# A change to a kernel

A Trainium2 kernel in Tile. Each change is traced through the code before it is run; then its result is given, and at the end why.

## The reference

~~~python
import numpy as np
def setup_inputs():
    m, k, n = 4096, 4096, 4096
    return {
        "a": np.random.randn(m, k).astype(np.float32),
        "b": np.random.randn(k, n).astype(np.float32),
    }
def reference(a: np.ndarray, b: np.ndarray) -> np.ndarray:
    x = np.matmul(a, b)
    return 0.5 * x * (1 + np.tanh(np.sqrt(2 / np.pi) * (x + 0.044715 * x**3)))
import ml_dtypes as _ml_dtypes
import numpy as _np
_setup_inputs, _reference = setup_inputs, reference
def setup_inputs():
    def given(v):
        return v.astype(_np.float32) if getattr(v, "dtype", None) == _np.float64 else v
    return {name: given(v) for name, v in _setup_inputs().items()}
def reference(**inputs):
    out = _reference(**inputs)
    one = not isinstance(out, (tuple, list))
    got = [_np.asarray(v).astype(t) for v, t in zip([out] if one else out, ['float32'])]
    return got[0] if one else tuple(got)
import numpy as _np_drawn
_drawn = setup_inputs
def setup_inputs():
    _np_drawn.random.seed(234168313)
    return _drawn()
~~~

## The kernel

This version passes the check below.

~~~python
from contextlib import ExitStack
import concourse.bass as bass
import concourse.tile as tile
from concourse import mybir
from concourse._compat import with_exitstack
F32 = mybir.dt.float32
F16 = mybir.dt.float16
BF16 = mybir.dt.bfloat16
U32 = mybir.dt.uint32
I32 = mybir.dt.int32
ACT = mybir.ActivationFunctionType
ALU = mybir.AluOpType
AX = mybir.AxisListType
P = 128
Q = 32
NC = 512
KC = 1024
NJ = KC // P
RUN = KC // 4
RT = 4
TM = RT * P
AHEAD = 2
PRODUCTS = [
    ("Y", "11", ("12", "22", 1)),
    ("X", ("11", "12", -1), "22"),
    ("X", ("12", "22", -1), ("21", "22", 1)),
    ("X", ("11", "22", -1), ("11", "22", -1)),
    ("X", "22", ("21", "11", 1)),
    ("Y", ("22", "21", -1), "11"),
    ("Y", ("21", "11", -1), ("11", "12", 1)),
]
NP = len(PRODUCTS)
QPH = 4
SQUARE_MAX = 2.0**26
A_LOW, A_RATIO = 2.0**-8, 16.0
B_LOW, B_RATIO = 2.0**-13, 64.0
TOTAL_MAX = 2.0**60
def general_path(tc, a, b, out):
    nc = tc.nc
    M, K = a.shape
    _, N = b.shape
    NCHK = K // KC
    a_v = a.rearrange("(x mm) (c g r) -> c g mm x r", mm=Q, g=4, r=RUN)
    b_v = b.rearrange("(c p j) n -> c p j n", p=P, j=NJ)
    with ExitStack() as ctx:
        pool = ctx.enter_context(tc.tile_pool(name="gen", bufs=2))
        psum_pool = ctx.enter_context(tc.tile_pool(name="gps", bufs=2, space=bass.MemoryType.PSUM))
        with tc.For_i(0, N, NC) as n0:
            bc = pool.tile([P, NCHK, NJ, NC], BF16, name="gB", tag="gB")
            for c in range(NCHK):
                nc.gpsimd.dma_start(out=bc[:, c, :, :], in_=b_v[c, :, :, bass.ds(n0, NC)])
            for t in range(M // P):
                at = pool.tile([P, NCHK, NJ, P], BF16, name="gA", tag="gA")
                for c in range(NCHK):
                    s = pool.tile([P, 4, RUN], BF16, name="gS", tag="gS")
                    for g in range(4):
                        nc.gpsimd.dma_start(
                            out=s[g * Q : (g + 1) * Q, :, :], in_=a_v[c, g, :, 4 * t : 4 * t + 4, :]
                        )
                    nc.vector.transpose(
                        at[:, c, :, :].rearrange("p j (mb q) -> p j mb q", q=Q),
                        s.rearrange("p mb (q j) -> p j mb q", j=NJ),
                    )
                acc = psum_pool.tile([P, NC], F32, name="gacc", tag="gacc")
                for c in range(NCHK):
                    for j in range(NJ):
                        nc.tensor.matmul(
                            acc[:, :], at[:, c, j, :], bc[:, c, j, :],
                            start=(c == 0 and j == 0), stop=(c == NCHK - 1 and j == NJ - 1),
                        )
                y = pool.tile([P, NC], F32, name="gy", tag="gy")
                nc.scalar.activation(y[:, :], acc[:, :], ACT.Gelu_apprx_tanh)
                nc.sync.dma_start(out=out[t * P : (t + 1) * P, bass.ds(n0, NC)], in_=y[:, :])
@with_exitstack
def half_path(
    ctx: ExitStack,
    tc: tile.TileContext,
    a: bass.AP,
    b: bass.AP,
    out: bass.AP,
):
    nc = tc.nc
    M, K = a.shape
    _, N = b.shape
    MH, KH, NH = M // 2, K // 2, N // 2
    NMB = MH // TM
    NNB = NH // NC
    CH = KH // KC
    pool = ctx.enter_context(tc.tile_pool(name="sb", bufs=1))
    psum_pool = ctx.enter_context(tc.tile_pool(name="psum", bufs=1, space=bass.MemoryType.PSUM))
    dram_pool = ctx.enter_context(tc.tile_pool(name="dram", bufs=1, space=bass.MemoryType.DRAM))
    n_seg = M * K // (P * RUN)
    stat_a = pool.tile([P, n_seg], F32, name="stat_a", tag="stat_a")
    stat_b = pool.tile([P, 3, 2 * NNB], F32, name="stat_b", tag="stat_b")
    segments = iter(range(n_seg))
    checks = iter(range(2 * NNB))
    a_v = a.rearrange("(x mm) (c g r) -> c g mm x r", mm=Q, g=4, r=RUN)
    b_v = b.rearrange("(c p j) n -> c p j n", p=P, j=NJ)
    a_tiles, b_tiles = {}, {}
    a_slot = {"11": 0, "12": 1, "22": 2, "21": 3}
    b_slot = {"12": 0, "22": 1, "21": 2, "11": 3}
    staged = {}
    def load_a(mb, quad, c):
        ih, kh = int(quad[0]) - 1, int(quad[1]) - 1
        x0 = (ih * MH + mb * TM) // Q
        s = pool.tile([P, TM // Q, RUN], F16, name="stage", tag="stage", bufs=2)
        for g in range(4):
            nc.gpsimd.dma_start(
                out=s[g * Q : (g + 1) * Q, :, :],
                in_=a_v[kh * CH + c, g, :, x0 : x0 + TM // Q, :],
            )
        staged[mb, quad, c] = s
    def turn_a(mb, quad, c):
        s = staged.pop((mb, quad, c))
        t = pool.tile([P, NJ // 2, TM * 2], F16, name="aT", tag=f"aT{a_slot[quad]}{c}")
        src = s.bitcast(U32).rearrange("p mb (q jj) -> p jj mb q", q=Q)
        dst = t.bitcast(U32).rearrange("p jj (mb q) -> p jj mb q", q=Q)
        nc.vector.transpose(dst, src)
        a_tiles[mb, quad, c] = t
        for x in range(TM // Q):
            k = next(segments)
            junk = pool.tile([P, RUN], BF16, name="junk", tag="junk")
            nc.scalar.activation(
                junk[:, :], s[:, x, :], ACT.Square, accum_out=stat_a[:, k : k + 1]
            )
    def load_b(nb, quad, c):
        kh, jh = int(quad[0]) - 1, int(quad[1]) - 1
        n0 = jh * NH + nb * NC
        t = pool.tile([P, NJ, NC], F16, name="bR", tag=f"bR{b_slot[quad]}{c}")
        nc.gpsimd.dma_start(out=t[:, :, :], in_=b_v[kh * CH + c, :, :, n0 : n0 + NC])
        b_tiles[nb, quad, c] = t
    def part(tiles, blk, quad, q):
        t = tiles[blk, quad, q // 2].rearrange("p x y -> p (x y)")
        w = 4 * NC
        return t[:, (q % 2) * w : (q % 2 + 1) * w]
    energy, squares = {}, {}
    W = 2 * NC
    def square_b(nb, quad, c, h):
        src = b_tiles[nb, quad, c].rearrange("p x y -> p (x y)")[:, h * W : (h + 1) * W]
        half = quad[1]
        if half not in energy:
            t = energy[half] = pool.tile([P, W], BF16, name="energy", tag=f"energy{half}")
        else:
            t = pool.tile([P, W], BF16, name="square", tag="square", bufs=2)
            squares.setdefault(half, []).append(t)
        nc.scalar.activation(t[:, :], src, ACT.Square)
    def add_squares():
        for half in squares:
            for t in squares[half]:
                tt(energy[half], energy[half], t, ALU.add)
        squares.clear()
    def weigh_b():
        for half in sorted(energy):
            k, t = next(checks), energy[half]
            nc.vector.tensor_tensor(out=t[:, :NC], in0=t[:, :NC], in1=t[:, NC:], op=ALU.add)
            for r, op in enumerate((ALU.max, ALU.min, ALU.add)):
                nc.vector.tensor_reduce(
                    out=stat_b[:, r, k : k + 1], in_=t[:, :NC], axis=AX.X, op=op
                )
        energy.clear()
    def gather():
        s = pool.tile([P, 6], F32, name="seen", tag="seen")
        for r, op in enumerate((ALU.max, ALU.min, ALU.add)):
            nc.vector.tensor_reduce(out=s[:, r : r + 1], in_=stat_a[:, :], axis=AX.X, op=op)
            nc.vector.tensor_reduce(out=s[:, 3 + r : 4 + r], in_=stat_b[:, r, :], axis=AX.X, op=op)
        d = dram_pool.tile([P, 6], F32, name="seen_d", tag="seen_d")
        nc.sync.dma_start(out=d[:, :], in_=s[:, :])
        return d
    def verdict(d):
        row = {}
        for f in (0, 3):
            row[f] = pool.tile([P, W], BF16, name="row", tag=f"energy{1 + f // 3}").bitcast(F32)
            row[f] = row[f][0:1, : 3 * P].rearrange("o (p f) -> o p f", f=3)
            nc.sync.dma_start(
                out=row[f], in_=d.rearrange("(o p) f -> o p f", o=1)[:, :, f : f + 3]
            )
        v = pool.tile([1, 6], F32, name="v", tag="v")
        for r, op in enumerate((ALU.max, ALU.min, ALU.add)):
            for f in (r, 3 + r):
                nc.vector.tensor_reduce(
                    out=v[:, f : f + 1], in_=row[f - r][:, :, r], axis=AX.X, op=op
                )
        ok = pool.tile([1, 9], F32, name="ok", tag="ok")
        k = 0
        for f, low, ratio in ((0, A_LOW, A_RATIO), (3, B_LOW, B_RATIO)):
            for src, bound, op in (
                (f, SQUARE_MAX, ALU.is_le), (f + 1, low, ALU.is_ge), (f + 2, TOTAL_MAX, ALU.is_le)
            ):
                nc.vector.tensor_scalar(
                    out=ok[:, k : k + 1], in0=v[:, src : src + 1], scalar1=bound, scalar2=None, op0=op
                )
                k += 1
            nc.vector.tensor_scalar(
                out=v[:, f + 1 : f + 2], in0=v[:, f + 1 : f + 2], scalar1=ratio, scalar2=None, op0=ALU.mult
            )
            nc.vector.tensor_tensor(
                out=ok[:, k : k + 1], in0=v[:, f : f + 1], in1=v[:, f + 1 : f + 2], op=ALU.is_le
            )
            k += 1
        nc.vector.tensor_reduce(out=ok[:, 8:9], in_=ok[:, 0:8], axis=AX.X, op=ALU.min)
        flag = pool.tile([1, 1], I32, name="flag", tag="flag")
        nc.vector.tensor_copy(out=flag[:, :], in_=ok[:, 8:9])
        return flag
    sums = {}
    def make_sums(mb, nb, s, q):
        _, oa, ob = PRODUCTS[s]
        got = []
        for tiles, blk, o, tag in ((a_tiles, mb, oa, "aS"), (b_tiles, nb, ob, "bS")):
            if isinstance(o, str):
                got.append(part(tiles, blk, o, q))
                continue
            t = pool.tile([P, 4 * NC], F16, name=tag, tag=tag, bufs=AHEAD + 1)
            nc.vector.tensor_tensor(
                out=t[:, :], in0=part(tiles, blk, o[0], q), in1=part(tiles, blk, o[1], q),
                op=ALU.add if o[2] > 0 else ALU.subtract,
            )
            got.append(t)
        sums[mb, nb, s, q] = got
    groups = []
    order = list(range(NNB))
    for mb in range(NMB):
        groups += [(mb, nb) for nb in order]
        order = order[-1:] + order[:-1]
    banks = {}
    post = {}
    def multiply(gi, s, q):
        mb, nb = groups[gi]
        chain = PRODUCTS[s][0]
        first = q == 0 and (s == 0 or s == 1)
        sa, sb = sums.pop((mb, nb, s, q))
        sa = sa.rearrange("p (jj m e) -> p jj m e", jj=2, e=2)
        sb = sb.rearrange("p (kt n) -> p kt n", n=NC)
        for i in range(RT):
            if first:
                par = (gi + (chain == "Y")) % 2
                banks[chain, i] = psum_pool.tile([P, NC], F32, name=f"acc{chain}", tag=f"bank{par}{i}")
            for j in range(4):
                nc.tensor.matmul(
                    banks[chain, i][:, :],
                    sa[:, j // 2, i * P : (i + 1) * P, j % 2],
                    sb[:, j, :],
                    start=first and j == 0,
                    stop=q == QPH - 1 and j == 3,
                    skip_group_check=True,
                )
            if q == QPH - 1:
                settle(gi, s, i)
    def keep(tag, src, bufs):
        t = pool.tile([P, NC], F32, name=tag, tag=tag, bufs=bufs)
        nc.scalar.copy(out=t[:, :], in_=src[:, :])
        return t
    def emit(gi, i, ih, jh, y, src):
        mb, nb = groups[gi]
        nc.scalar.activation(y[:, :], src[:, :], ACT.Gelu_apprx_tanh)
        r0 = ih * MH + mb * TM + i * P
        c0 = jh * NH + nb * NC
        nc.sync.dma_start(out=out[r0 : r0 + P, c0 : c0 + NC], in_=y[:, :])
    def new_y():
        return pool.tile([P, NC], F32, name="y", tag="y", bufs=4)
    def tt(o, x, y, op):
        nc.vector.tensor_tensor(out=o[:, :], in0=x[:, :], in1=y[:, :], op=op)
    def settle(gi, s, i):
        X, Y = banks.get(("X", i)), banks.get(("Y", i))
        if s == 1:
            m5 = keep("m5", X, 2)
            y = new_y()
            tt(y, Y, m5, ALU.subtract)
            emit(gi, i, 0, 1, y, y)
        elif s == 2:
            post["x7", i] = keep("x7", X, RT)
        elif s == 3:
            x1 = post["x1", i] = keep("x1", X, RT)
            x7 = post["x7", i]
            tt(x7, x1, x7, ALU.subtract)
            tt(x1, Y, x1, ALU.subtract)
        elif s == 4:
            y = new_y()
            emit(gi, i, 0, 0, y, X)
            x1 = post["x1", i]
            tt(x1, X, x1, ALU.add)
        elif s == 5:
            y = new_y()
            tt(y, post.pop(("x1", i)), Y, ALU.subtract)
            emit(gi, i, 1, 0, y, y)
        elif s == 6:
            y = new_y()
            tt(y, Y, post.pop(("x7", i)), ALU.add)
            emit(gi, i, 1, 1, y, y)
    before = {}
    def at(gi, s, q, fn, *args):
        before.setdefault((gi * NP + s) * QPH + q, []).append((fn, args))
    def load_and_turn(gi, quad, c):
        load_a(0, quad, c)
        turn_a(0, quad, c)
    first = -AHEAD * QPH
    T0 = -3
    for c in range(CH):
        at(0, 0, T0 + 2 * c, load_a, 0, "11", c)
        at(0, 0, T0 + 2 * c, load_b, 0, "12", c)
        at(0, 0, T0 + 2 * c, load_b, 0, "22", c)
        at(0, 0, T0 + 2 * c, turn_a, 0, "11", c)
    for c in range(CH):
        at(0, 0, c, load_a, 0, "12", c)
        at(0, 0, 1 + 2 * c, turn_a, 0, "12", c)
    for c in range(CH):
        at(0, 0, 2 + c, load_a, 0, "22", c)
        at(0, 0, 2 + c, load_b, 0, "21", c)
        at(0, 1, 1 + 2 * c, turn_a, 0, "22", c)
    for c in range(CH):
        at(0, 1, c, load_b, 0, "11", c)
    for c in range(CH):
        at(0, 1, 2 + c, load_a, 0, "21", c)
        at(0, 2, 1 + 2 * c, turn_a, 0, "21", c)
    nxt_b = {"12": "22", "22": "21", "21": "12", "11": "11"}
    nxt_a = {"11": "12", "12": "22", "22": "11", "21": "21"}
    def move_slots(slots, nxt):
        old = dict(slots)
        for quad in slots:
            slots[quad] = old[nxt[quad]]
    for gi in range(len(groups) - 1):
        (mb, nb), (mb1, nb1) = groups[gi], groups[gi + 1]
        na, nbb = mb1 != mb, nb1 != nb
        if na:
            at(gi, 3, 0, move_slots, a_slot, nxt_a)
        if nbb:
            at(gi, 3, 0, move_slots, b_slot, nxt_b)
        for c in range(CH):
            if nbb:
                at(gi, 3, 2 * c + 1, load_b, nb1, "12", c)
                at(gi, 4, 2 * c + 1, load_b, nb1, "22", c)
                at(gi, 6, 2 * c + 1, load_b, nb1, "21", c)
            if na:
                at(gi, 4, c, load_a, mb1, "11", c)
                at(gi, 5, 2 * c, turn_a, mb1, "11", c)
                at(gi, 5, 2 * c + 1, load_a, mb1, "12", c)
                at(gi, 6, 2 * c, turn_a, mb1, "12", c)
                at(gi, 6, 2 * c + 1, load_a, mb1, "22", c)
                at(gi + 1, 0, 2 * c + 1, turn_a, mb1, "22", c)
                at(gi + 1, 1, c, load_a, mb1, "21", c)
                at(gi + 1, 3 + c, 0, turn_a, mb1, "21", c)
            if nbb:
                at(gi, 6, 2 * c + 1, load_b, nb1, "11", c)
    for mb in range(NMB):
        gi = mb * NNB + 1
        nb = groups[gi][1]
        pieces = [(quad, c, h) for quad in ("22", "12", "21", "11") for c in range(CH) for h in range(NJ // 2)]
        for x, piece in enumerate(pieces):
            n = x // 2 if x < 16 else x - 8
            at(gi, n // QPH, n % QPH, square_b, nb, *piece)
            at(gi, (n + 1) // QPH, (n + 1) % QPH, add_squares)
        at(gi, 6, 2, weigh_b)
    said = {}
    def ask():
        said["seen"] = gather()
    def answer():
        said["flag"] = verdict(said["seen"])
    def read():
        said["value"] = nc.values_load(
            said["flag"][0:1, 0:1], min_val=0, max_val=1,
            skip_runtime_bounds_check_because="a comparison's result",
        )
    at(len(groups) - 2, 0, 0, ask)
    at(len(groups) - 2, 3, 0, answer)
    at(len(groups) - 1, 0, 0, read)
    with tc.manual_schedule():
        steps = [(gi, s, q) for gi in range(len(groups)) for s in range(NP) for q in range(QPH)]
        for n in range(T0, len(steps)):
            for fn, args in before.get(n, ()):
                fn(*args)
            if 0 <= n + AHEAD < len(steps):
                gi, s, q = steps[n + AHEAD]
                make_sums(*groups[gi], s, q)
            if n >= 0:
                multiply(*steps[n])
    return said["value"]
def kernel_body(tc: tile.TileContext, a: bass.AP, b: bass.AP, out: bass.AP):
    stands = half_path(tc, a, b, out)
    with tc.If(stands == 0):
        general_path(tc, a, b, out)
_INS = ['a', 'b']
_OUTS = [((4096, 4096), 'float32')]
def kernel(**inputs):
    import numpy as _np
    import concourse.bacc as _bacc
    import concourse.tile as _tile
    from concourse import mybir as _mybir
    from concourse.bass_utils import run_bass_kernel_spmd as _run
    nc = _bacc.Bacc("TRN2", target_bir_lowering=False, num_devices=1)
    arrays, args = {}, []
    for name in _INS:
        a = _np.ascontiguousarray(inputs[name])
        if a.dtype.kind in "iu":
            a = a.astype(_np.int64)
        arrays[f"in_{name}_dram"] = a
        args.append(nc.dram_tensor(f"in_{name}_dram", a.shape, _mybir.dt.from_np(a.dtype), kind="ExternalInput").ap())
    for i, (shape, dtype) in enumerate(_OUTS):
        dt = _mybir.dt.from_np(_np.dtype(dtype))
        args.append(nc.dram_tensor(f"out_{i}_dram", shape, dt, kind="ExternalOutput").ap())
    with _tile.TileContext(nc) as tc:
        kernel_body(tc, *args)
    r = _run(nc, [arrays], core_ids=[0])
    got = tuple(r.results[0][f"out_{i}_dram"] for i in range(len(_OUTS)))
    return got[0]
~~~

## The check

Each version is built for the chip and then run in the instruction-level simulator with its race detector on. The run must end, and the outputs must be finite and agree with the reference within bounds. A version can fail by a data race, a semaphore race, a deadlock, NaN or inf, wrong values, a read of memory that it has not written, or a refusal by the build. The simulator fills memory that was never written with NaN and refuses most reads of bytes that still belong to an earlier tile. Tile gives a tile its slot at its first write; tiles of one tag take their slots in the order in which the code first writes them, while other ready work may be reordered; a deadlock over slots is found when the kernel is built. The race detector takes semaphore waits and drains, with what follows from them, as order. Queue order serves between TensorE's matmuls and transposes, except in the row-tile case below; on another engine it does not order a compute instruction's write after an earlier compute instruction's read, whatever the distance. It also counts as data races, when nothing orders them, two engines on one PSUM bank and 32-partition quadrant, reads included; two matmuls from different row tiles of one tiling mode into one bank and quadrant; and two Pool instructions in which different Q7 cores both read or both write the same 16 partitions, the cores being counted from each operand's start partition. A wait on an engine's compute instruction covers its earlier compute instructions. Most reads of SBUF or PSUM bytes last written under another tensor's name are refused, padding included.

## Change 1, to the kernel above

~~~diff
--- before.py
+++ after.py
@@ -32,8 +32,8 @@
 NP = len(PRODUCTS)
 QPH = 4
 SQUARE_MAX = 2.0**26
-A_LOW, A_RATIO = 2.0**-8, 16.0
-B_LOW, B_RATIO = 2.0**-13, 64.0
+SQUARE_MIN = 2.0**-6
+RATIO = 4.0
 TOTAL_MAX = 2.0**60
 def general_path(tc, a, b, out):
     nc = tc.nc
@@ -89,13 +89,14 @@
     pool = ctx.enter_context(tc.tile_pool(name="sb", bufs=1))
     psum_pool = ctx.enter_context(tc.tile_pool(name="psum", bufs=1, space=bass.MemoryType.PSUM))
     dram_pool = ctx.enter_context(tc.tile_pool(name="dram", bufs=1, space=bass.MemoryType.DRAM))
-    n_seg = M * K // (P * RUN)
-    stat_a = pool.tile([P, n_seg], F32, name="stat_a", tag="stat_a")
-    stat_b = pool.tile([P, 3, 2 * NNB], F32, name="stat_b", tag="stat_b")
-    segments = iter(range(n_seg))
-    checks = iter(range(2 * NNB))
+    NX = TM // Q
+    stats = {
+        which: pool.tile([P, 2 * n * NX], F32, name=f"stat_{which}", tag=f"stat_{which}")
+        for which, n in (("a", NMB), ("b", NNB))
+    }
+    checks = {which: iter(range(stats[which].shape[1] // NX)) for which in stats}
     a_v = a.rearrange("(x mm) (c g r) -> c g mm x r", mm=Q, g=4, r=RUN)
-    b_v = b.rearrange("(c p j) n -> c p j n", p=P, j=NJ)
+    b_v = b.rearrange("(c g jj q e) n -> c g e q jj n", g=4, q=Q, e=2, jj=NJ // 2)
     a_tiles, b_tiles = {}, {}
     a_slot = {"11": 0, "12": 1, "22": 2, "21": 3}
     b_slot = {"12": 0, "22": 1, "21": 2, "11": 3}
@@ -113,56 +114,58 @@
     def turn_a(mb, quad, c):
         s = staged.pop((mb, quad, c))
         t = pool.tile([P, NJ // 2, TM * 2], F16, name="aT", tag=f"aT{a_slot[quad]}{c}")
-        src = s.bitcast(U32).rearrange("p mb (q jj) -> p jj mb q", q=Q)
+        src = s.bitcast(U32).rearrange("p mb (jj q) -> p jj mb q", q=Q)
         dst = t.bitcast(U32).rearrange("p jj (mb q) -> p jj mb q", q=Q)
         nc.vector.transpose(dst, src)
         a_tiles[mb, quad, c] = t
-        for x in range(TM // Q):
-            k = next(segments)
-            junk = pool.tile([P, RUN], BF16, name="junk", tag="junk")
-            nc.scalar.activation(
-                junk[:, :], s[:, x, :], ACT.Square, accum_out=stat_a[:, k : k + 1]
-            )
     def load_b(nb, quad, c):
         kh, jh = int(quad[0]) - 1, int(quad[1]) - 1
         n0 = jh * NH + nb * NC
         t = pool.tile([P, NJ, NC], F16, name="bR", tag=f"bR{b_slot[quad]}{c}")
-        nc.gpsimd.dma_start(out=t[:, :, :], in_=b_v[kh * CH + c, :, :, n0 : n0 + NC])
+        for g in range(4):
+            for e in range(2):
+                nc.gpsimd.dma_start(
+                    out=t[g * Q : (g + 1) * Q, e::2, :],
+                    in_=b_v[kh * CH + c, g, e, :, :, n0 : n0 + NC],
+                )
         b_tiles[nb, quad, c] = t
     def part(tiles, blk, quad, q):
         t = tiles[blk, quad, q // 2].rearrange("p x y -> p (x y)")
         w = 4 * NC
         return t[:, (q % 2) * w : (q % 2 + 1) * w]
-    energy, squares = {}, {}
+    energy, squares = {}, []
     W = 2 * NC
-    def square_b(nb, quad, c, h):
-        src = b_tiles[nb, quad, c].rearrange("p x y -> p (x y)")[:, h * W : (h + 1) * W]
-        half = quad[1]
+    def square(which, blk, quad, c, h):
+        src = (a_tiles if which == "a" else b_tiles)[blk, quad, c]
+        src = src.rearrange("p x y -> p (x y)")[:, h * W : (h + 1) * W]
+        half = quad[which == "b"]
         if half not in energy:
             t = energy[half] = pool.tile([P, W], BF16, name="energy", tag=f"energy{half}")
         else:
             t = pool.tile([P, W], BF16, name="square", tag="square", bufs=2)
-            squares.setdefault(half, []).append(t)
+            squares.append((half, t))
         nc.scalar.activation(t[:, :], src, ACT.Square)
     def add_squares():
-        for half in squares:
-            for t in squares[half]:
-                tt(energy[half], energy[half], t, ALU.add)
+        for half, t in squares:
+            tt(energy[half], energy[half], t, ALU.add)
         squares.clear()
-    def weigh_b():
+    def weigh(which):
         for half in sorted(energy):
-            k, t = next(checks), energy[half]
-            nc.vector.tensor_tensor(out=t[:, :NC], in0=t[:, :NC], in1=t[:, NC:], op=ALU.add)
-            for r, op in enumerate((ALU.max, ALU.min, ALU.add)):
-                nc.vector.tensor_reduce(
-                    out=stat_b[:, r, k : k + 1], in_=t[:, :NC], axis=AX.X, op=op
-                )
+            k, t = next(checks[which]), energy[half]
+            pair = t.rearrange("p (m e) -> p e m", e=2) if which == "a" else t.rearrange("p (e m) -> p e m", e=2)
+            u = pool.tile([P, W], BF16, name="square", tag="square", bufs=2)
+            nc.vector.tensor_tensor(out=u[:, :NC], in0=pair[:, 0, :], in1=pair[:, 1, :], op=ALU.add)
+            nc.vector.transpose(u[:, NC:], u[:, :NC])
+            nc.vector.tensor_reduce(
+                out=stats[which][:, k * NX : (k + 1) * NX],
+                in_=u[:, NC:].rearrange("p (x q) -> p x q", q=Q), axis=AX.X, op=ALU.add,
+            )
         energy.clear()
     def gather():
         s = pool.tile([P, 6], F32, name="seen", tag="seen")
         for r, op in enumerate((ALU.max, ALU.min, ALU.add)):
-            nc.vector.tensor_reduce(out=s[:, r : r + 1], in_=stat_a[:, :], axis=AX.X, op=op)
-            nc.vector.tensor_reduce(out=s[:, 3 + r : 4 + r], in_=stat_b[:, r, :], axis=AX.X, op=op)
+            for f, which in ((r, "a"), (3 + r, "b")):
+                nc.vector.tensor_reduce(out=s[:, f : f + 1], in_=stats[which][:, :], axis=AX.X, op=op)
         d = dram_pool.tile([P, 6], F32, name="seen_d", tag="seen_d")
         nc.sync.dma_start(out=d[:, :], in_=s[:, :])
         return d
@@ -182,16 +185,16 @@
                 )
         ok = pool.tile([1, 9], F32, name="ok", tag="ok")
         k = 0
-        for f, low, ratio in ((0, A_LOW, A_RATIO), (3, B_LOW, B_RATIO)):
+        for f in (0, 3):
             for src, bound, op in (
-                (f, SQUARE_MAX, ALU.is_le), (f + 1, low, ALU.is_ge), (f + 2, TOTAL_MAX, ALU.is_le)
+                (f, SQUARE_MAX, ALU.is_le), (f + 1, SQUARE_MIN, ALU.is_ge), (f + 2, TOTAL_MAX, ALU.is_le)
             ):
                 nc.vector.tensor_scalar(
                     out=ok[:, k : k + 1], in0=v[:, src : src + 1], scalar1=bound, scalar2=None, op0=op
                 )
                 k += 1
             nc.vector.tensor_scalar(
-                out=v[:, f + 1 : f + 2], in0=v[:, f + 1 : f + 2], scalar1=ratio, scalar2=None, op0=ALU.mult
+                out=v[:, f + 1 : f + 2], in0=v[:, f + 1 : f + 2], scalar1=RATIO, scalar2=None, op0=ALU.mult
             )
             nc.vector.tensor_tensor(
                 out=ok[:, k : k + 1], in0=v[:, f : f + 1], in1=v[:, f + 1 : f + 2], op=ALU.is_le
@@ -249,6 +252,11 @@
         t = pool.tile([P, NC], F32, name=tag, tag=tag, bufs=bufs)
         nc.scalar.copy(out=t[:, :], in_=src[:, :])
         return t
+    waiting = []
+    def flush():
+        for args in waiting:
+            emit(*args)
+        waiting.clear()
     def emit(gi, i, ih, jh, y, src):
         mb, nb = groups[gi]
         nc.scalar.activation(y[:, :], src[:, :], ACT.Gelu_apprx_tanh)
@@ -263,9 +271,10 @@
         X, Y = banks.get(("X", i)), banks.get(("Y", i))
         if s == 1:
             m5 = keep("m5", X, 2)
+            flush()
             y = new_y()
             tt(y, Y, m5, ALU.subtract)
-            emit(gi, i, 0, 1, y, y)
+            waiting.append((gi, i, 0, 1, y, y))
         elif s == 2:
             post["x7", i] = keep("x7", X, RT)
         elif s == 3:
@@ -281,36 +290,30 @@
         elif s == 5:
             y = new_y()
             tt(y, post.pop(("x1", i)), Y, ALU.subtract)
-            emit(gi, i, 1, 0, y, y)
+            flush()
+            waiting.append((gi, i, 1, 0, y, y))
         elif s == 6:
             y = new_y()
             tt(y, Y, post.pop(("x7", i)), ALU.add)
-            emit(gi, i, 1, 1, y, y)
+            flush()
+            waiting.append((gi, i, 1, 1, y, y))
     before = {}
     def at(gi, s, q, fn, *args):
         before.setdefault((gi * NP + s) * QPH + q, []).append((fn, args))
-    def load_and_turn(gi, quad, c):
-        load_a(0, quad, c)
-        turn_a(0, quad, c)
-    first = -AHEAD * QPH
     T0 = -3
-    for c in range(CH):
-        at(0, 0, T0 + 2 * c, load_a, 0, "11", c)
-        at(0, 0, T0 + 2 * c, load_b, 0, "12", c)
-        at(0, 0, T0 + 2 * c, load_b, 0, "22", c)
-        at(0, 0, T0 + 2 * c, turn_a, 0, "11", c)
-    for c in range(CH):
-        at(0, 0, c, load_a, 0, "12", c)
-        at(0, 0, 1 + 2 * c, turn_a, 0, "12", c)
-    for c in range(CH):
-        at(0, 0, 2 + c, load_a, 0, "22", c)
-        at(0, 0, 2 + c, load_b, 0, "21", c)
-        at(0, 1, 1 + 2 * c, turn_a, 0, "22", c)
-    for c in range(CH):
-        at(0, 1, c, load_b, 0, "11", c)
-    for c in range(CH):
-        at(0, 1, 2 + c, load_a, 0, "21", c)
-        at(0, 2, 1 + 2 * c, turn_a, 0, "21", c)
+    for step, quads in (
+        (-3, ("A11 0", "B12 0", "B22 0", "T11 0", "A11 1", "B12 1", "B22 1")),
+        (0, ("T11 1", "A12 0", "A12 1")),
+        (2, ("T12 0", "A22 0", "B21 0")),
+        (4, ("T12 1", "A22 1", "B21 1", "B11 0")),
+        (6, ("T22 0", "B11 1", "A21 0")),
+        (8, ("T22 1", "A21 1")),
+        (18, ("T21 0",)),
+        (20, ("T21 1",)),
+    ):
+        for what in quads:
+            fn = {"A": load_a, "B": load_b, "T": turn_a}[what[0]]
+            at(0, 0, step, fn, 0, what[1:3], int(what[4]))
     nxt_b = {"12": "22", "22": "21", "21": "12", "11": "11"}
     nxt_a = {"11": "12", "12": "22", "22": "11", "21": "21"}
     def move_slots(slots, nxt):
@@ -341,14 +344,18 @@
             if nbb:
                 at(gi, 6, 2 * c + 1, load_b, nb1, "11", c)
     for mb in range(NMB):
-        gi = mb * NNB + 1
-        nb = groups[gi][1]
-        pieces = [(quad, c, h) for quad in ("22", "12", "21", "11") for c in range(CH) for h in range(NJ // 2)]
-        for x, piece in enumerate(pieces):
-            n = x // 2 if x < 16 else x - 8
-            at(gi, n // QPH, n % QPH, square_b, nb, *piece)
-            at(gi, (n + 1) // QPH, (n + 1) % QPH, add_squares)
-        at(gi, 6, 2, weigh_b)
+        for which, gi in (("b", mb * NNB + 1), ("a", mb * NNB + 2)):
+            blk = groups[gi][which == "b"]
+            pieces = [
+                (quad, c, h) for quad in ("22", "12", "21", "11")
+                for c in range(CH) for h in range(NJ // 2)
+            ]
+            n_two = len(pieces) - NP * QPH + 2
+            for x, piece in enumerate(pieces):
+                n = max(x // 2, x - n_two)
+                at(gi, n // QPH, n % QPH, square, which, blk, *piece)
+                at(gi, (n + 1) // QPH, (n + 1) % QPH, add_squares)
+            at(gi, 6, 2, weigh, which)
     said = {}
     def ask():
         said["seen"] = gather()
@@ -359,9 +366,9 @@
             said["flag"][0:1, 0:1], min_val=0, max_val=1,
             skip_runtime_bounds_check_because="a comparison's result",
         )
-    at(len(groups) - 2, 0, 0, ask)
-    at(len(groups) - 2, 3, 0, answer)
-    at(len(groups) - 1, 0, 0, read)
+    at(len(groups) - 1, 0, 0, ask)
+    at(len(groups) - 1, 2, 0, answer)
+    at(len(groups) - 1, 4, 0, read)
     with tc.manual_schedule():
         steps = [(gi, s, q) for gi in range(len(groups)) for s in range(NP) for q in range(QPH)]
         for n in range(T0, len(steps)):
@@ -370,8 +377,10 @@
             if 0 <= n + AHEAD < len(steps):
                 gi, s, q = steps[n + AHEAD]
                 make_sums(*groups[gi], s, q)
+            flush()
             if n >= 0:
                 multiply(*steps[n])
+        flush()
     return said["value"]
 def kernel_body(tc: tile.TileContext, a: bass.AP, b: bass.AP, out: bass.AP):
     stands = half_path(tc, a, b, out)
~~~

### Trace

1. Hunks in order.
 - Constants: one `SQUARE_MIN` and one `RATIO` replace the A and B pairs.
 - `stat_a`/`stat_b` become `stats["a"]`, `stats["b"]`, each [128, 2·4·16 = 128] F32; `checks` holds 8 indices each. `b_v` is re-split.
 - `turn_a`: source view `(q jj)` becomes `(jj q)`; the `junk` activations go. `load_b`: eight DMAs instead of one.
 - `square`, `add_squares`, `weigh`: serve both matrices; tags `energy1/2`, `square`.
 - `gather`, `verdict`: new names and bounds.
 - `waiting`/`flush`: delay some `emit` calls; tag `y`, bufs=4.
 - Prologue becomes a table of steps. Square schedule: b in group 4mb+1, a in group 4mb+2. `ask`/`answer` move into group 15, and `read` moves to (15,4,0).

2. Do A and B still agree on k? `s` is [128,16,256] F16, as U32 [128,16,128]. With `(jj q)`, word jj·32+q holds r = 64jj+2q+e. After the 32x32 transpose, partition 32g+q and slot (jj, m, e) hold k = 256g+64jj+2q+e. The new `b_v` split `(c g jj q e)` with jj=4, q=32, e=2 gives the same 256g+64jj+2q+e. It lands at `t[g*Q:(g+1)*Q, e::2, :]`, so j = 2jj+e. `multiply` pairs `sa[:, j//2, ..., j%2]` with `sb[:, j, :]`: same jj and e. Contraction indices match.

3. Are all bytes of `bR` written, with legal operands? g in 0..3 covers 128 partitions; e in 0,1 covers j 0..7; n is 512 wide. Each DMA is [32,4,512] on both sides, partition in dim 0 and the last dim contiguous. The F32 to F16 cast is issued from `nc.gpsimd`, which the Trainium skill's DMA page requires for a cast. Writes are disjoint, and readers depend on the tile. It closes.

4. Does the prologue feed `make_sums` in time? Step m is summed at n = m-2, after `before[n]`.
 - m=0 (n=-2): T11 0, B12 0, B22 0 at -3. m=2 (n=0): T11 1 at 0, B12 1, B22 1 at -3.
 - m=4 (n=2): T12 0 at 2. m=6 (n=4): T12 1 at 4.
 - m=8 (n=6): T22 0 at 6, B21 0 at 2. m=10 (n=8): T22 1 at 8, B21 1 at 4.
 - m=12, 14 (n=10, 12): B11 0 at 4, B11 1 at 6.
 - m=20 (n=18): T21 0 at 18. m=22 (n=20): T21 1 at 20.
 Every key exists before its use.

5. `stage` has two slots. Load order is A11 0, A11 1, A12 0, A12 1, A22 0, A22 1, A21 0, A21 1. Before A12 0, T11 0 has been written; before A12 1, T11 1; before A22 0, T12 0; before A22 1, T12 1; before A21 0, T22 0; before A21 1, T22 1. No load waits for a turn that the code places after it. A21's late turns at 18 and 20 meet no other load: `na` is first true at group 3. No cycle.

6. Square schedule: 32 pieces, `n_two` = 32-28+2 = 6, n = max(x//2, x-6). x=0,1 give n=0; x=12 gives 6; x=31 gives 25. The last add is at 26 = (6,2), registered before `weigh`. Steps with two squares end with x=10,11 at n=5. At each step the adds for the previous step are registered before that step's squares, so two `square` slots suffice.

7. Are b tiles overwritten before being squared? Slots for the next nb: new 12 goes over old 22 at steps 13 and 15; old 22 is squared at n=0..3. New 22 goes over old 21 at 17 and 19; old 21 c0 is squared at 10..13 and c1 at 14..17. New 21 goes over old 12 at 25 and 27; old 12 ends at 9. New 11 goes over old 11 at 25 (c0) and 27 (c1); c0 is squared at 18..21, c1 at 22..25. Every square precedes the replacement in code, with c1's last piece at 25 against 27.

8. A tiles: group 4mb+2 falls after the last turn of quadrant 21 at (4mb, 4, 0), and before `move_slots` at (4mb+3, 3, 0). All eight tiles are live. `groups[gi][which == "b"]` picks mb for a and nb for b. For b, the rotated orders give nb = 1, 0, 3, 2, so every block is covered once.

9. `weigh`. For a, a 1024-wide piece is (m e), for b (e m); both views give [128,512]. `u[:, :NC]` is written by the add, `u[:, NC:]` by the transpose, then read as (16, 32). The VectorE page says the transpose works in 32x32 blocks, so each row m or column n ends on a partition and reduction over q sums the 32 partitions. All operands start at partition 0; inputs are BF16, the reduction's output F32. Two `u` tiles use the two `square` slots after the adds have freed them.

10. Do the statistics fill? Each matrix calls `weigh` 4 times with 2 halves, 8 × 16 = 128 columns: full. The last is a at (14,6,2), before `ask` at (15,0,0). `seen`, `seen_d` and the energy-tag rows follow in order; `answer` at (15,2,0) comes after both energy tiles' last reads. `read` at (15,4,0) waits on work already issued.

11. Do the thresholds choose the general path? Each statistic sums 2·2·4·2·32 = 1024 squares of normal values: mean 1024, deviation about 45. Extremes near 800 and 1280 give a ratio near 1.6, under 4, with bf16 rounding well below that slack. The minimum exceeds 2^-6, and the total over all statistics, about 128·128·1024 = 2^24, is below 2^60. The flag is 1.

12. Delayed emits. In s=1, i=0: y0 is subtracted and queued. i=1: `keep`, flush of y0, then y1. After i=3, y3 remains until the loop's `flush()` before the next `multiply`. s=4 emits at once, with the list empty. s=5 and s=6 write the new y, then flush the older one; the trailing `flush()` sends the last. At most two y tiles are unemitted against four slots, so no y waits on an emit placed behind it. `waiting` stores gi, so the coordinates are right.

13. Does delay hold a PSUM bank? The delayed sources are y in SBUF; X and Y are still read inside `settle`. In s=4 the ACT read and the DVE read of X keep the order Tile gives one bank. Bank parity is untouched.

14. Space: `junk` (512 B) goes, `stat_a` falls from 2048 B to 512 B, and b's statistics grow from 96 B to 512 B. The net is a decrease.

15. Weighing: no fault was met. The riskiest new access is the interleaved `bR` load paired with the re-ordered A transpose; `b_v`'s `(c g jj q e)` split closes it. Residual doubt sits in the builder's acceptance of the flat BF16 transpose in `weigh`. The forecast is a pass.

Verdict before the run: it passes the check (chance of passing: 84 in 100).

### Result

The version passed the check. It also gave the right result on a Trainium2 chip.

## Why change 1 passed

A near version deadlocked:

~~~text
DeadlockException: Deadlock detected!
Tile row_11052 (needed by I-11053, InstDMACopy from kernel.py::177) is waiting for a slot of tag 'energy1' of pool 'sb' (bufs=1); all of that tag's slots are held by energy_10829.
Tile square_11130 (needed by I-11131, InstActivation from kernel.py::147) is waiting for a slot of tag 'square' (without tag= or offset=, a tile's tag is its name) of pool 'sb' (bufs=2); all of that tag's slots are held by square_11050, square_11107.
Tile bR_11150 (needed by I-11151, InstDMACopy from kernel.py::127) is waiting for a slot of tag 'bR01' of pool 'sb' (bufs=1); all of that tag's slots are held by bR_10428.
[cut]
~~~

From that version to this one:

~~~diff
--- before.py
+++ after.py
@@ -367,7 +367,7 @@
             skip_runtime_bounds_check_because="a comparison's result",
         )
-    at(len(groups) - 2, 0, 0, ask)
-    at(len(groups) - 2, 3, 0, answer)
-    at(len(groups) - 1, 0, 0, read)
+    at(len(groups) - 1, 0, 0, ask)
+    at(len(groups) - 1, 2, 0, answer)
+    at(len(groups) - 1, 4, 0, read)
     with tc.manual_schedule():
         steps = [(gi, s, q) for gi in range(len(groups)) for s in range(NP) for q in range(QPH)]
~~~

The place that could most easily break is the `row` tile in `verdict`, which borrows the tag `energy1` or `energy2` at bufs=1. This version squares A in group 4mb+2, so the last round runs in group 14: the `energy1` tile is first written at step 4 there and last read by `weigh` at (14,6,2). The lines `at(len(groups) - 1, 0, 0, ask)` and `at(len(groups) - 1, 2, 0, answer)` put both after that, in group 15, which squares nothing.

The near version kept `answer` at (14,3,0). Its message names a `row` tile waiting for `energy1`, held by `energy_10829`, and a `square` tile waiting while two are held. Likely the reductions that read `row` stood ahead of the remaining adds and `weigh` on the VectorE stream under `tc.manual_schedule()`, so the energy tile could not be released; the stuck `bR01` load likely follows from that.

The deciding rule comes from the code and message: the single slot must be released before `row` gets it. Before the change, the last round was group 13, with `weigh_b` at (13,6,2), so asking in group 14 was safe. The near `ask` at (14,0,0) also preceded the last `stats["a"]` columns; that read was not run.

The trace in hindsight. The forecast was right. Step 10 decided it: it puts the last `weigh` at (14,6,2), `ask` at (15,0,0) and `answer` at (15,2,0), after both energy tiles' last reads. One detail of step 8 is false: for mb = 0 the prologue line `(20, ("T21 1",)),` puts the last turn of quadrant 21 at (0,5,0), not at (0,4,0); that is still before group 2, so the step's conclusion holds. Recounted: 32 pieces with `n_two` 6 end at step 25, 8 × 16 fills 128 columns, and 16 × 2 × 32 gives 1024 squares per statistic. Step 15 named the `bR` load as the riskiest access, where the near run points to the reused energy tag. The pass settles its doubt about the build accepting the flat BF16 transpose in `weigh`.

To carry over. When a change moves or adds a round of work that holds a one-slot tag under `tc.manual_schedule()`, check that every other tile borrowing that tag is either finished with before the round's first write or issued after the new last use, and that every reader of the gathered results is issued after the new last use.
